# A change to a kernel

A Trainium2 kernel in raw Bass. Each change is traced through the code before it is run; then its result is given, and at the end why.

## The inputs

From the reference program:

~~~python
D_MODEL = 1024
BATCH = 1
SEQ = 1024
DEPTH = 2
N_A_LAYERS = DEPTH // 2
N_B_LAYERS = DEPTH - N_A_LAYERS
M_HEADS = 4
M_V_DIM = D_MODEL // M_HEADS
M_QK_DIM = M_V_DIM // 2
M_CHUNK = 128
GATE_CAP = 15.0
M_IN_DIM = 2 * M_HEADS * M_QK_DIM + 2 * D_MODEL + 2 * M_HEADS
A_HEADS = 16
A_KV_HEADS = 4
A_GROUP = A_HEADS // A_KV_HEADS
A_HEAD_DIM = 64
WINDOW = 128
ROPE_DIM = A_HEAD_DIM // 4
ROPE_THETA = 500000.0
D_FF = 4 * D_MODEL
DEEPNORM_ALPHA = (2 * DEPTH) ** 0.25
DEEPNORM_BETA = (8 * DEPTH) ** -0.25
LN_EPS = 1e-5
RMS_EPS = 1e-6
N_MOD = 6
kernel_name = "yoco_mlstm_swa_sink_hybrid"
F32 = jnp.float32
_drawn_inputs = setup_inputs
def setup_inputs(seed: int = 0) -> dict:
    key = jax.random.key(seed)
    ks = jax.random.split(key, 24)
    nrm = jax.random.normal
    D = D_MODEL
    kv_dim = A_KV_HEADS * A_HEAD_DIM
    x = nrm(ks[0], (BATCH, SEQ, D), F32)
    c = nrm(ks[1], (BATCH, D), F32)
    offsets = jax.random.randint(ks[2], (BATCH, 1), 0, 1024, dtype=jnp.int32)
    positions = offsets + jnp.arange(SEQ, dtype=jnp.int32)[None, :]
    ada_w = nrm(ks[3], (DEPTH, D, N_MOD * D), F32) * (0.1 * D ** -0.5)
    ada_b = nrm(ks[4], (DEPTH, N_MOD * D), F32) * 0.01
    kv_ada_w = nrm(ks[5], (D, 2 * D), F32) * (0.1 * D ** -0.5)
    kv_ada_b = nrm(ks[6], (2 * D,), F32) * 0.01
    a_w_in = nrm(ks[7], (N_A_LAYERS, D, M_IN_DIM), F32) * D ** -0.5
    b_i = nrm(ks[8], (N_A_LAYERS, M_HEADS), F32) * 0.01
    b_f = jnp.linspace(3.0, 6.0, M_HEADS, dtype=F32)[None, :] + nrm(ks[9], (N_A_LAYERS, M_HEADS), F32) * 0.01
    a_b_gates = jnp.concatenate([b_i, b_f], axis=-1)
    a_norm_w = 1.0 + 0.02 * nrm(ks[10], (N_A_LAYERS, D), F32)
    a_w_out = nrm(ks[11], (N_A_LAYERS, D, D), F32) * (D ** -0.5 * DEEPNORM_BETA)
    w_k = nrm(ks[12], (D, kv_dim), F32) * D ** -0.5
    w_v = nrm(ks[13], (D, kv_dim), F32) * (D ** -0.5 * DEEPNORM_BETA)
    w_kv = jnp.concatenate([w_k, w_v], axis=-1)
    b_w_q = nrm(ks[14], (N_B_LAYERS, D, A_HEADS * A_HEAD_DIM), F32) * D ** -0.5
    b_sinks = nrm(ks[15], (N_B_LAYERS, A_HEADS), F32) * 0.5
    b_w_o = nrm(ks[16], (N_B_LAYERS, A_HEADS * A_HEAD_DIM, D), F32) * ((A_HEADS * A_HEAD_DIM) ** -0.5 * DEEPNORM_BETA)
    mlp_w_up = nrm(ks[17], (DEPTH, D, D_FF), F32) * D ** -0.5
    mlp_w_down = nrm(ks[18], (DEPTH, D_FF, D), F32) * (D_FF ** -0.5 * DEEPNORM_BETA)
    ln_g = 1.0 + 0.02 * nrm(ks[19], (2 * DEPTH, D), F32)
    ln_b = 0.02 * nrm(ks[20], (2 * DEPTH, D), F32)
    return {"x": x, "c": c, "positions": positions, "ada_w": ada_w, "ada_b": ada_b,
            "kv_ada_w": kv_ada_w, "kv_ada_b": kv_ada_b, "a_w_in": a_w_in, "a_b_gates": a_b_gates,
            "a_norm_w": a_norm_w, "a_w_out": a_w_out, "w_kv": w_kv, "b_w_q": b_w_q,
            "b_sinks": b_sinks, "b_w_o": b_w_o, "mlp_w_up": mlp_w_up, "mlp_w_down": mlp_w_down,
            "ln_g": ln_g, "ln_b": ln_b}
def setup_inputs(seed=0):
    import zlib
    import numpy as np
    out = dict(_drawn_inputs(seed))
    spreads = {}
    factors = {'ada_b': 4.497,
     'kv_ada_w': 4.989,
     'kv_ada_b': 30.505,
     'a_norm_w': 26.567,
     'b_sinks': 38.656}
    for name, (base, spread) in spreads.items():
        noise = np.random.default_rng([zlib.crc32(name.encode()), seed]).standard_normal(out[name].shape)
        drawn = base * np.exp(spread * noise) if base else spread * noise
        out[name] = __import__('jax').numpy.asarray(drawn.astype(out[name].dtype))
    for name, factor in factors.items():
        out[name] = (out[name] * factor).astype(out[name].dtype)
    return out
~~~

## The kernel

This version passes the check below. Parts that the changes do not touch are left out, as marked.

~~~python
import math
from contextlib import ExitStack
import numpy as np
import concourse.bass as bass
from concourse import mybir
F32 = mybir.dt.float32
F32R = mybir.dt.float32r
I32 = mybir.dt.int32
ALU = mybir.AluOpType
ACT = mybir.ActivationFunctionType
P = 128
S = 1024
D = 1024
DFF = 4 * D
T = S // P
K = D // P
HALF = 512
H = 4
DV = D // H
HC = H * T
# ... lines 21 to 23 left out
HD = 64
GROUP = 4
ROT = HD // 4
# ... lines 27 to 36 left out
SC_M0, SH_M0, G_M0, SH_F0, SC_F0, G_F0, SH_KV, SC_KV, SH_M1, SC_M1, G_M1, SH_F1, SC_F1, G_F1 = range(14)
NVEC = 14
# ... lines 39 to 46 left out
RING = 3
# ... lines 48 to 65 left out
    before = [x for x in range(w) if slot_of(x) == slot_of(w)]
# ... lines 67 to 73 left out
def load_order():
    out = []
    def ada(v, ks=range(K)):
# ... lines 77 to 109 left out
ORDER = load_order()
NUMBER = {x: n for n, x in enumerate(ORDER)}
LOADS_MLP0, LOADS_MLP1 = NUMBER["w", W_MLP0 + 4], NUMBER["w", W_MLP1 + 4]
N_LOADS = len(ORDER)
# ... lines 114 to 179 left out
def build(nc, stream, early, xt, x, consts, out):
    ctx = ExitStack()
    def sb(name, shape, dt=F32, where=ctx):
        return where.enter_context(nc.sbuf_tensor(name, shape, dt))
    def sem(name):
        return ctx.enter_context(nc.semaphore(name))
    with ctx:
# ... lines 187 to 194 left out
        stage = sb("stage", [P, 2, D])
        scratch = sb("scratch", [P, 2, HALF])
        acc = sb("acc", [P, D])
        mods = sb("mods", [P, NVEC, K])
        mulv = sb("mulv", [P, 5, K])
        addv = sb("addv", [P, 5, K])
        fcols = sb("fcols", [P, 7, K])
        ident = sb("ident", [P, P])
        ones = sb("ones", [P, 1])
        cs = sb("cs", [P, 2, K])
# ... lines 205 to 207 left out
        neghalf = sb("neghalf", [P, H])
# ... lines 209 to 213 left out
        gate_row = sb("gate_row", [P, H * (DV + 1)])
        with ExitStack() as a:
            negm = sb("negm", [HC, P], where=a)
            winter = sb("winter", [HC, P], where=a)
            cols = sb("cols", [P, 5, HC], where=a)
# ... lines 219 to 236 left out
        with ExitStack() as a:
            probst = sb("probst", [P, 2, HALF], where=a)
# ... lines 239 to 255 left out
        ps = ctx.enter_context(nc.psum_tensor("ps", [P, 8, HALF], F32))
        M = RING
        X = RING + 1
        rows_dram = nc.dram_tensor("rows_dram", (2, HC, P), F32, kind="Internal").ap()
        resid_dram = nc.dram_tensor("resid_dram", (T, P, D), F32, kind="Internal").ap()
# ... lines 261 to 266 stand in the diff
        loads_used = sem("loads_used")
        scaled = sem("scaled")
        hi_ready = sem("hi_ready")
        released = sem("released")
# ... lines 271 to 278 left out
        sum_done = sem("sum_done")
        sum_read = sem("sum_read")
# ... lines 281 to 345 left out
        def early_chunk(vec, k):
            return (early_place if vec else aux)[:, k * D:(k + 1) * D]
        class Steps:
            def __init__(self, eng, s):
                self.eng, self.sem, self.n = eng, s, 0
            def mark(self, ins):
                ins.then_inc(self.sem, 1)
                self.n += 1
                self.eng.wait_ge(self.sem, self.n)
        def wait_evac(eng, g, i=0, per=0):
# ... lines 356 to 359 left out
            eng.wait_ge(s, count[before] + 1 + per * i)
# ... lines 361 to 374 left out
        def loaded(eng, n, i=0, per=0):
            eng.wait_ge(stage_loaded[n % 2], 16 * (n // 2 + 1) + 8 * per * i)
        block = ctx.enter_context(nc.Block())
        @block.sync
        def _(sp):
            sp.dma_start(cs[:, 0, :], consts["c"]).then_inc(c_in, 16)
            for vec in range(2):
# ... lines 382 to 389 stand in the diff
                    sp.wait_ge(loads_used, 2 * i + (b - 1))
                    sp.dma_start(stage[:, b, :], stream[2 * i + b]).then_inc(stage_loaded[b], 16)
            for t in range(T):
                sp.wait_ge(final_ready, t + 1)
                sp.dma_start(out[t * P:(t + 1) * P, :], resid[:, t, 0:D]).then_inc(stored, 16)
            sp.wait_ge(stored, 16 * T)
        @block.gpsimd
        def _(pool):
            step = Steps(pool, pool_step)
            pool.wait_ge(gate_v, 11)
            pool.wait_ge(gate_e, 7)
            for w, src in enumerate((negm, winter)):
                pool.dma_start(rows_dram[w], src[:]).then_inc(rows_out, 16)
            pool.wait_ge(rows_out, 32)
            def chunk_rows(w, c, dst, landed):
                src = rows_dram[w].rearrange("(h t) n -> t h n", t=T)[c]
                pool.dma_start(dst, src.partition_broadcast(P)).then_inc(landed, 16)
# ... lines 407 to 418 left out
            for c in range(T):
# ... lines 420 to 422 left out
                pool.tensor_tensor(mean, mean, neghalf[:], ALU.pow).then_inc(rms_ready, 1)
# ... lines 424 to 463 left out
            for dst, src in ((lnrows[:, 1, :], "ln_g"), (acc[:], "ln_b")):
                pool.dma_start(dst, consts[src][1].partition_broadcast(P)).then_inc(rows_in, 16)
            pool.wait_ge(rows_in, 64)
            pool.tensor_scalar(lnrows[:, 1, :], lnrows[:, 1, :], ALPHA, None, ALU.mult)
            pool.tensor_scalar(acc[:], acc[:], ALPHA, None, ALU.mult).then_inc(rows_ready, 1)
# ... lines 469 to 495 left out
        def _(act):
            act.dma_start(mods[:], consts["mod_bias"]).then_inc(mod_bias_in, 16)
            for dst, name in ((ident[:], "ident"), (fcols[:], "fcols"),
                              (pair_sum[:], "pair_sum"), (gw[:], "gate_w")):
                act.dma_start(dst, consts[name]).then_inc(consts_in, 16)
            act.dma_start(gt[:, 0, :], consts["gate_b"].partition_broadcast(P)).then_inc(consts_in, 16)
            act.wait_ge(c_in, 16)
            act.activation(cs[:, 1, :], cs[:, 0, :], ACT.Exp, scale=-1.0).then_inc(gate_e, 1)
            def split(n, w, i=0, per=0):
                if is_scaled(w):
                    act.wait_ge(scaled, SCALED_BEFORE[n] + 1 + 4 * i)
                else:
                    loaded(act, n, i, per)
                former = former_in_slot(w)
                if former is not None:
                    if early_release(former):
                        act.wait_ge(released, early_release(former))
                    else:
                        act.wait_ge(group_done, groups_through(former) + 24 * i)
                act.activation(whi[:, slot_of(w), :], stage[:, n % 2, :], ACT.Copy).then_inc(hi_ready, 1)
# ... lines 516 to 524 stand in the diff
                act.wait_ge(u_made, k + 1)
                act.wait_ge(u_made_by_act, k + 1)
                act.activation(uhi[:, k, :], resid[:, k, 0:S], ACT.Copy).then_inc(u_hi, 1)
            act.wait_ge(consts_in, 80)
            act.activation(gws[:, :, 0:8], gw[:], ACT.Copy).then_inc(gate_e, 1)
            splits(2, 3)
# ... lines 531 to 539 left out
            splits(4, 5, 6)
            act.wait_ge(gate_m, 1)
            act.activation(scratch[0:16], ps[0:16, X:X + 2, :], ACT.Copy).then_inc(gate_e, 1)
# ... lines 543 to 549 left out
            splits(7)
            evac_qk(2)
            splits(8)
            evac_qk(3)
            splits(9)
            evac_qk(4)
            splits(10)
# ... lines 557 to 613 left out
            def make_u(event, t, mul, add):
                cut = slice(t * P, (t + 1) * P)
# ... lines 616 to 625 left out
            def make_gate_row(g):
                for half in range(2):
                    act.wait_ge(group_done, g + half + 1)
                    act.activation(gate_row[:, half * HALF:(half + 1) * HALF], ps[:, (g + half) % RING, :],
                                   ACT.Identity, bias=ones[:, 0:1]).then_inc(act_evac, 1)
# ... lines 631 to 658 left out
            def mlp_up(first, w0, load0, h0, i=0, per=0):
                for u in range(8):
                    f, half = UP[u]
                    cut = slice(half * HALF, (half + 1) * HALF)
                    act.wait_ge(group_done, first + u + 1 + 24 * i)
                    act.activation(h_whole[:, f, cut], ps[:, (first + u) % RING, :], ACT.Relu).then_inc(act_evac, 1)
                    act.wait_ge(relu_sq, h0 + u + 1 + 8 * i)
                    act.activation(hhi[:, f, cut], h_whole[:, f, cut], ACT.Copy).then_inc(h_hi, 1)
# ... lines 667 to 684 left out
            def evac_kt(t):
                act.wait_ge(kt_done, t + 1)
                act.activation(kt[:, :, t * P:(t + 1) * P],
                               ps[:, M, 0:2 * P].rearrange("p (m n) -> p m n", m=2), ACT.Copy).then_inc(kt_evac, 1)
# ... lines 689 to 704 left out
            def exps(n):
                p, r = n // 2, n % 2
                lo, small, dst = P if p % T == 0 else 0, att[:, p % 2], probs_of(n)
# ... lines 708 to 722 left out
            def out_hi(p):
# ... lines 724 to 727 left out
                act.activation(uhi[:, 4 * m:4 * m + 4, b * P:(b + 1) * P],
                               ps[:, X + 3, :].rearrange("p (k n) -> p k n", k=4), ACT.Copy).then_inc(at_hi, 1)
# ... lines 730 to 736 left out
            for p in range(PAIRS):
# ... lines 738 to 746 left out
                splits(*LATE.get(p, ()))
            splits(114, 115)
            for t in range(T):
# ... lines 750 to 752 left out
                if t == 4:
                    splits(116, 117)
                if t >= LAG:
                    make_u(TR_LN2, t - LAG, mulv[:, 4, :], addv[:, 4, :])
            for t in range(T - LAG, T):
                make_u(TR_LN2, t, mulv[:, 4, :], addv[:, 4, :])
# ... lines 759 to 764 left out
        def _(v):
            step = Steps(v, dve_step)
            v.memset(ones[:], 1.0).then_inc(gate_v, 1)
            v.wait_ge(gate_e, 1)
            v.wait_ge(c_in, 16)
            step.mark(v.tensor_scalar(cs[:, 1, :], cs[:, 1, :], 1.0, None, ALU.add))
            step.mark(v.reciprocal(cs[:, 1, :], cs[:, 1, :]))
            step.mark(v.tensor_tensor(cs[:, 0, :], cs[:, 0, :], cs[:, 1, :], ALU.mult))
            def ada(n, k, i=0, per=0):
                loaded(v, n, i, per)
                if k == 0:
                    ins = v.tensor_scalar(acc[:], stage[:, n % 2, :], cs[:, 0, 0:1], None, ALU.mult)
                else:
                    v.wait_ge(loads_used, n + per * i)
                    ins = v.scalar_tensor_tensor(acc[:], stage[:, n % 2, :], cs[:, 0, k:k + 1], acc[:],
                                                 ALU.mult, ALU.add)
                ins.then_inc(loads_used, 1)
# ... lines 782 to 791 stand in the diff
                if is_scaled(w):
                    loaded(v, n, i, per)
                    src = stage[:, n % 2, :]
                    gate = gate_row[:, 0:D]
                    if W_OUT <= w < W_MLP0 or W_OP <= w < W_MLP1:
                        nh = (w - W_OUT if w < W_MLP0 else w - W_OP) // 4
                        src = src.rearrange("p (k n) -> p k n", k=2)
                        gate = gate[:, nh * HALF:(nh + 1) * HALF].unsqueeze(1).to_broadcast([P, 2, HALF])
                    v.tensor_tensor(src, src, gate, ALU.mult).then_inc(scaled, 1)
            def low(n, w, i=0, per=0):
                v.wait_ge(hi_ready, WEIGHTS_BEFORE[n] + 1 + 8 * i)
                v.tensor_tensor(wlo[:, slot_of(w), :], stage[:, n % 2, :], fr(whi[:, slot_of(w), :]),
                                ALU.subtract).then_inc(loads_used, 1)
            def preps(*blocks):
                for w in blocks:
# ... lines 807 to 813 stand in the diff
                    return
                step.mark(v.tensor_tensor(addv[:, j, :], mulv[:, j, :], fcols[:, 3 + ln, :], ALU.mult))
                step.mark(v.tensor_tensor(addv[:, j, :], addv[:, j, :], mods[:, sh, :], ALU.add))
                step.mark(v.tensor_tensor(mulv[:, j, :], mulv[:, j, :], fcols[:, ln, :], ALU.mult))
            def first_u(k):
                v.wait_ge(xt_in[k], 16)
                v.tensor_scalar(resid[:, k, 0:HALF], resid[:, k, 0:HALF], mulv[:, 0, k:k + 1], addv[:, 0, k:k + 1],
                                ALU.mult, ALU.add).then_inc(u_made, 1)
# ... lines 822 to 855 stand in the diff
            v.wait_ge(gate_m, 2)
            v.tensor_tensor(gt[:, 1, :].rearrange("p (g t) -> p g t", t=T),
                            ps[:, M, 0:T * 8].rearrange("p (t g) -> p g t", g=8),
                            gt[:, 0, :].rearrange("p (g t) -> p g t", t=T), ALU.add).then_inc(gate_v, 1)
# ... lines 860 to 872 left out
            preps(7)
# ... lines 874 to 876 left out
            step.mark(v.tensor_copy(row[:, 0:2, :], ps[0:HC, M, 0:2 * P].rearrange("p (a n) -> p a n", a=2)))
# ... lines 878 to 881 left out
            preps(8)
# ... lines 883 to 886 left out
            step.mark(v.tensor_copy(gt[0:1, 3, :], ps[0:1, M, 0:2 * HC]))
            step.mark(v.tensor_tensor(sums, ends, sums, ALU.add))
            for h in range(H):
                part = slice(h * T, (h + 1) * T)
# ... lines 891 to 906 left out
            v.tensor_copy(cols[:], ps[:, M, 0:5 * HC].rearrange("p (a n) -> p a n", a=5)).then_inc(gate_v, 1)
# ... lines 908 to 910 left out
            def evac_v(nh, t):
                g = FIRST["v"] + T * nh + t
                v.wait_ge(group_done, g + 1)
                dst = resid[:, t, :].rearrange("p (h n) -> p h n", h=H)[:, 2 * nh:2 * nh + 2, 0:DV]
                v.tensor_copy(dst, ps[:, g % RING, :].rearrange("p (h n) -> p h n", h=2)).then_inc(dve_evac, 1)
# ... lines 916 to 940 left out
            def apply_gate(nh, t):
# ... lines 942 to 944 left out
                part = two_heads(t, nh)
                e = e.rearrange("p (h n) -> p h n", h=2)
                v.scalar_tensor_tensor(part, e, 1.0, part, ALU.add, ALU.mult).then_inc(gated, 1)
# ... lines 948 to 950 left out
            def take_raw(c, pair):
# ... lines 952 to 954 left out
                v.tensor_copy(r[:, 2 * pair:2 * pair + 2], ps[:, X + 2:X + 4, DV])
                v.tensor_copy(two_heads(c, pair), ps[:, X + 2:X + 4, 0:DV]).then_inc(raw_ready, 1)
            def update(c, h):
                if c < T - 1:
                    v.wait_ge(state_done, H * c + h + 1)
                    v.scalar_tensor_tensor(cstate[:, h, :], cstate[:, h, :],
                                           cols[:, 4, h * T + c:h * T + c + 1],
                                           ps[:, M, 0:DV + 1], ALU.mult, ALU.add).then_inc(c_updated, 1)
            for c in range(T):
# ... lines 964 to 974 left out
                step.mark(v.tensor_tensor(r, r, cols[:, 3, :].rearrange("p (h t) -> p h t", t=T)[:, :, c],
# ... lines 976 to 984 left out
                if c in (2, 4):
                    preps(19 + c // 2)
                if c == T - 1:
                    preps(22, 23)
                update(c, 3)
# ... lines 990 to 996 stand in the diff
                last.then_inc(diag_ready, 1)
            def gate_row_made(name):
                v.wait_ge(act_evac, ACT_BEFORE[FIRST[name] + 2])
            def take_u(event, t, mul, add):
                cut = slice(t * P, (t + 1) * P)
                v.wait_ge(tr_done, 2 * (event + t) + 2)
                for k in range(4):
                    src = ps[:, X + 2 * (t % 2) + 1, k * P:(k + 1) * P]
                    if add is None:
                        last = v.tensor_scalar(u_whole[:, 4 + k, cut], src, mul[:, 4 + k:5 + k], None, ALU.mult)
                    else:
                        last = v.tensor_scalar(u_whole[:, 4 + k, cut], src, mul[:, 4 + k:5 + k],
                                               add[:, 4 + k:5 + k], ALU.mult, ALU.add)
                last.then_inc(tr_taken[1], 1)
            def make_lo(event, t):
                for j in range(2):
                    v.wait_ge(ut_hi, 2 * (event + t) + j + 1)
                    cut = slice(t * P, (t + 1) * P)
                    v.tensor_tensor(ulo[:, 4 * j:4 * j + 4, cut], u_whole[:, 4 * j:4 * j + 4, cut],
                                    fr(uhi[:, 4 * j:4 * j + 4, cut]), ALU.subtract).then_inc(ut_ready, 1)
            take_mod(G_F0)
            diagonal(G_M0)
            for t in range(T):
                if t == 4:
                    gate_row_made("gm0")
                    preps(24, 25)
                if t == T - 2:
                    preps(26, 27)
# ... lines 1025 to 1041 left out
            def add_out(g, t, nh, alpha):
                v.wait_ge(group_done, g + 1)
                dst = resid[:, t, nh * HALF:(nh + 1) * HALF]
# ... lines 1045 to 1095 left out
            def mlp_chunk(first, w0, load0, h0, i=0, per=0, with_ada=False, tail=None, residual=None):
                for u in range(8):
                    f, half = UP[u]
                    cut = slice(half * HALF, (half + 1) * HALF)
                    q = h_whole[:, f, cut]
# ... lines 1101 to 1103 left out
                    if w < N_W:
                        scale(load0 + u, w, i, per)
                    v.wait_ge(h_hi, h0 + u + 1 + 8 * i)
                    v.tensor_tensor(hlo[:, f, cut], q, fr(hhi[:, f, cut]), ALU.subtract).then_inc(h_ready, 1)
                    if w < N_W:
                        low(load0 + u, w, i, per)
# ... lines 1110 to 1112 left out
                for d in range(16):
# ... lines 1114 to 1117 left out
                    v.wait_ge(h_written, before + (t + 1 if residual else T))
                    v.wait_ge(group_done, g + 1 + 24 * i)
                    v.wait_ge(dve_evac, DVE_BEFORE[g] - 15 + 16 * i)
                    dst = resid[:, t, nh * HALF:(nh + 1) * HALF]
# ... lines 1122 to 1128 stand in the diff
                    if tail and nh == 1:
                        v.wait_ge(dve_evac, DVE_BEFORE[g] + 1)
                        tail(t)
            end = CHUNKS - 1
# ... lines 1133 to 1137 left out
            modulation(2, SC_KV, SH_KV, ln=1)
            modulation(3, SC_M1, SH_M1, ln=1)
            modulation(4, SC_F1, SH_F1, ln=2)
            def tail_kv(t):
                if t == T - 1:
                    preps(98, 99)
                norm(1, t)
                if t >= LAG:
                    take_u(TR_KV, t - LAG, mulv[:, 2, :], addv[:, 2, :])
# ... lines 1147 to 1150 left out
            for t in range(T - LAG, T):
                take_u(TR_KV, t, mulv[:, 2, :], addv[:, 2, :])
# ... lines 1153 to 1156 left out
            def rotate(src, dst, heads, t):
                def table(a, n):
                    return rope[:, t, a:a + n].unsqueeze(1).to_broadcast([P, heads, n])
                part = rtmp[:, :, 0:heads, :]
                step.mark(v.tensor_copy(dst, src))
                v.tensor_tensor(part[:, 1, :, 0:RH], src[:, :, RH:ROT], table(ROT, RH), ALU.mult)
                step.mark(v.tensor_tensor(part[:, 1, :, RH:ROT], src[:, :, 0:RH], table(ROT + RH, RH), ALU.mult))
                ins = v.tensor_tensor(part[:, 0], src[:, :, 0:ROT], table(0, ROT), ALU.mult)
                ins.then_inc(dve_evac, 1)
            def finish_rotation(dst, heads):
                part = rtmp[:, :, 0:heads, :]
                v.tensor_tensor(dst[:, :, 0:ROT], part[:, 0], part[:, 1], ALU.add).then_inc(roped, 1)
            for t in range(T):
# ... lines 1170 to 1178 left out
                dst = probs[:, t % 2, 0, :].rearrange("p (h d) -> p h d", d=HD)
# ... lines 1180 to 1193 left out
            def rotate_q(nh, t):
# ... lines 1195 to 1197 left out
                dst = resid[:, t, nh * HALF:(nh + 1) * HALF].rearrange("p (h d) -> p h d", d=HD)
# ... lines 1199 to 1220 left out
            def totals(n):
                p, cut = n // 2, slice(n % 2 * GROUP, (n % 2 + 1) * GROUP)
# ... lines 1223 to 1225 left out
                v.reciprocal(small[:, 5, cut], small[:, 5, cut]).then_inc(den_ready, 1)
            def out_lo(p):
                m, b = p // T, p % T
                cut = slice(b * P, (b + 1) * P)
                v.wait_ge(at_hi, p + 1)
                v.tensor_tensor(ulo[:, 4 * m:4 * m + 4, cut], ps[:, X + 3, :].rearrange("p (k n) -> p k n", k=4),
                                fr(uhi[:, 4 * m:4 * m + 4, cut]), ALU.subtract).then_inc(at_ready, 1)
            def affine_kv(t):
# ... lines 1234 to 1236 left out
                v.tensor_tensor(resid[:, t, 0:D], resid[:, t, 0:D], acc[:], ALU.add).then_inc(h_written, 1)
# ... lines 1238 to 1274 left out
            for t in range(T):
# ... lines 1276 to 1279 left out
                if t == 4:
                    gate_row_made("gf1")
                    preps(116, 117)
                if t >= LAG:
                    take_u(TR_LN2, t - LAG, mulv[:, 4, :], addv[:, 4, :])
# ... lines 1285 to 1287 left out
            for t in range(T - LAG, T):
                take_u(TR_LN2, t, mulv[:, 4, :], addv[:, 4, :])
# ... lines 1290 to 1307 left out
        def _(pe):
            def product(dst, left_hi, left_lo, right_hi, right_lo, start, stop):
                pe.matmul(dst, left_hi, right_hi, start=start, stop=False)
                pe.matmul(dst, left_hi, right_lo, start=False, stop=False)
                return pe.matmul(dst, left_lo, right_hi, start=False, stop=stop)
# ... lines 1313 to 1334 stand in the diff
                    wait_evac(pe, g + half)
                    for k in range(4):
                        last = pe.matmul(ps[:, (g + half) % RING, k * P:(k + 1) * P],
                                         ones[:, 0:1].to_broadcast([P, P]),
                                         acc[:, (4 * half + k) * P:(4 * half + k + 1) * P], start=True, stop=True)
                    last.then_inc(group_done, 1)
            def by_token(g, w0, t, part=(0, 1, 2, 3)):
                for j in part:
                    w = w0 + j
                    if t == 0:
                        need(w)
# ... lines 1346 to 1348 left out
                    for kk in range(2):
                        k = 2 * j + kk
                        cut, col = slice(t * P, (t + 1) * P), slice(kk * HALF, (kk + 1) * HALF)
                        last = product(ps[:, g % RING, :], uhi[:, k, cut], ulo[:, k, cut], whi[:, s, col],
# ... lines 1353 to 1355 left out
                if part[-1] == 3:
                    last.then_inc(group_done, 1)
            def last_two(g, w0):
                for n in range(2):
                    wait_evac(pe, g + n)
                for j in range(4):
                    s = slot_of(w0 + j)
                    for n in range(2):
                        cut = slice((T - 2 + n) * P, (T - 1 + n) * P)
                        for kk in range(2):
                            k, col = 2 * j + kk, slice(kk * HALF, (kk + 1) * HALF)
                            last = product(ps[:, (g + n) % RING, :], uhi[:, k, cut], ulo[:, k, cut], whi[:, s, col],
# ... lines 1368 to 1372 left out
            def transpose_tile(event, t, src, by_pairs=False):
                for j in range(2):
                    n = 2 * (event + t) + j
                    if n >= 4:
                        pe.wait_ge(tr_taken[j], n // 2 - 1)
                    for k in range(4):
                        at = k // 2 * HALF + j * DV + k % 2 * P if by_pairs else (4 * j + k) * P
# ... lines 1380 to 1394 stand in the diff
                                       start=(k == 0), stop=(k == K - 1))
                        if k == K - 1:
                            last.then_inc(group_done, 1)
            def qk_head(n, halves=(0, 1)):
                need(n)
                for half in halves:
                    g = FIRST["qk"] + 2 * n + half
                    wait_evac(pe, g)
                    cut = slice(half * HALF, (half + 1) * HALF)
                    s = slot_of(n)
                    for k in range(K):
                        col = slice(k * P, (k + 1) * P)
                        last = product(ps[:, g % RING, :], whi[:, s, col], wlo[:, s, col], uhi[:, k, cut],
                                       ulo[:, k, cut], start=(k == 0), stop=(k == K - 1))
# ... lines 1409 to 1415 stand in the diff
                for k in range(K):
                    pe.matmul(ps[0:16, X + half, :], gws[:, k, :], uhi[:, k, cut], start=(k == 0), stop=False)
                    last = pe.matmul(ps[0:16, X + half, :], gws[:, k, :], ulo[:, k, cut], start=False,
                                     stop=(k == K - 1))
# ... lines 1420 to 1422 left out
            for t in range(T):
                last = pe.matmul(ps[:, M, t * 8:(t + 1) * 8], scratch[0:16, t // 4, t % 4 * P:(t % 4 + 1) * P],
# ... lines 1425 to 1428 left out
            for j in range(2):
                last = pe.transpose(ps[0:HC, M, j * P:(j + 1) * P], gt[:, 1, j * HC:(j + 1) * HC], ident[:])
# ... lines 1431 to 1434 left out
            for j, r in enumerate((2, 4)):
                last = pe.matmul(ps[0:1, M, j * HC:(j + 1) * HC], row[:, r, P - 1:P], ident[0:HC, 0:HC],
# ... lines 1437 to 1440 left out
            pe.matmul(ps[0:HC, M, 0:1], gt[0:1, 2, HC:2 * HC], ones[0:1, 0:1], start=True,
# ... lines 1442 to 1444 left out
            for j, src in enumerate((row[:, 3, :], winter[:], row[:, 5, :], row[:, 6, :])):
                pe.transpose(ps[:, M, j * HC:(j + 1) * HC], src, ident[0:HC, 0:HC])
            pe.matmul(ps[:, M, 4 * HC:5 * HC], winter[:, P - 1:P].to_broadcast([HC, P]), ident[0:HC, 0:HC],
# ... lines 1448 to 1467 left out
            for nh in range(2):
                for t in range(T):
                    g = FIRST["v"] + T * nh + t
                    by_token(g, W_V + 4 * nh, t)
                    if nh == 1 and t == 0:
                        sum_vector(SH_F0)
# ... lines 1474 to 1476 left out
            sum_vector(SC_F0)
            def numerators(c, pair):
# ... lines 1479 to 1482 left out
                for h in (2 * pair, 2 * pair + 1):
                    val = resid[:, c, h * (DV + 1):(h + 1) * (DV + 1)]
                    last = pe.matmul(ps[:, X + 2 + h % 2, 0:DV + 1], qk[:, c, (H + h) * P:(H + h + 1) * P], val,
                                     start=True, stop=(c == 0))
                    if c:
                        pe.wait_ge(c_updated, H * (c - 1) + h + 1)
                        last = pe.matmul(ps[:, X + 2 + h % 2, 0:DV + 1], qk[:, c, h * P:(h + 1) * P],
                                         cstate[:, h, :], start=False, stop=True)
                    last.then_inc(num_done, 1)
            def state(c, h):
                if c < T - 1:
# ... lines 1494 to 1497 left out
                    pe.matmul(ps[:, M, 0:DV + 1], ktok[:, c % 2, h, :], val, start=True,
                              stop=True).then_inc(state_done, 1)
            for c in range(T):
                if c + 1 < T:
                    scores_and_keys(c + 1)
# ... lines 1503 to 1509 stand in the diff
                by_token(FIRST["o0"] + c, W_O, c, part=(2,))
                state(c, 2)
                by_token(FIRST["o0"] + c, W_O, c, part=(3,))
                state(c, 3)
            for t in range(T):
# ... lines 1515 to 1518 left out
                if t == 0:
                    pe.wait_ge(c_updated, H * (T - 1))
                    sum_vector(G_F0)
# ... lines 1522 to 1535 left out
            def second_half(name, gate, n, w0, ln, event, vec=None):
                for t in range(T):
                    g = half_group(name, t)
                    by_token(g, w0, t)
                    if t == 0 and vec:
                        sum_vector(vec)
# ... lines 1542 to 1546 left out
            def mlp_chunk(first, w0, load0, h0, i=0, per=0, with_ada=False, tail=None, head=None):
                for u in range(8):
                    f, half = UP[u]
                    g = first + u
                    if half == 0:
                        pe.wait_ge(loads_used, load0 + (CHUNK_LOADS.index(f) + 1 if f >= 2 else 0) + per * i)
                    pe.wait_ge(ut_ready, 2 * ((TR_LN0 if w0 < W_KV else TR_LN2) + T // 2 * (half + 1)))
                    wait_evac(pe, g, i, 16 if ENGINES[g - RING] == "D" else 8)
                    cut = slice(half * HALF, (half + 1) * HALF)
                    for k in range(K):
                        col = slice(k * P, (k + 1) * P)
                        last = product(ps[:, g % RING, :], whi[:, f % 2, col], wlo[:, f % 2, col],
                                       uhi[:, k, cut], ulo[:, k, cut], start=(k == 0), stop=(k == K - 1))
# ... lines 1560 to 1562 left out
                pe.wait_ge(loads_used, load0 + CHUNK_LOADS.index(7) + 1 + per * i)
                for d in range(16):
# ... lines 1565 to 1569 left out
                    cut, col = slice(t * P, (t + 1) * P), slice(nh * HALF, (nh + 1) * HALF)
                    for f in range(4):
                        last = product(ps[:, g % RING, :], hhi[:, f, cut], hlo[:, f, cut], whi[:, 2 + f, col],
                                       wlo[:, 2 + f, col], start=(f == 0), stop=(f == 3))
                    last.then_inc(group_done, 1)
                    if with_ada and d == 11:
                        sum_vector(SC_KV, i, load0 + 15, per)
# ... lines 1577 to 1583 left out
                      tail=lambda t: normed(TR_KV, 1, t))
            normed(TR_KV, 1, T - 2)
            def k_transposed(t):
                pe.wait_ge(roped, t + 1)
# ... lines 1588 to 1594 stand in the diff
            def q_input(t):
                pe.wait_ge(xhat_ready, T + t + 1)
                transpose_tile(TR_Q, t, resid[:, t, :])
            for t in range(T):
# ... lines 1599 to 1611 left out
            def query(nh, t, part=(0, 1, 2, 3)):
                pe.wait_ge(ut_ready, 2 * (TR_Q + t) + 2)
                by_token(QUERY_GROUP["q", nh, t], W_Q + 4 * nh, t, part)
# ... lines 1615 to 1622 left out
            def make_scores(p, half):
# ... lines 1624 to 1628 left out
                for gg in range(2):
                    g = 2 * half + gg
                    for r in range(2):
                        part, at = slice(r * HD, (r + 1) * HD), gg * 2 * P
# ... lines 1633 to 1700 left out
def arrange(inputs):
    f = {k: np.asarray(a) for k, a in inputs.items()}
    ada = [f["ada_w"][0].reshape(K, P, 6, D), f["kv_ada_w"].reshape(K, P, 2, D), f["ada_w"][1].reshape(K, P, 6, D)]
# ... lines 1704 to 1715 left out
    blocks = [up_blocks(a_in[:, 0:2 * nq]), half_blocks(a_in[:, 2 * nq:2 * nq + D]),
# ... lines 1717 to 1723 left out
    blocks = np.concatenate(blocks)
    stream = np.empty((N_LOADS, P, D), np.float32)
    for n, x in enumerate(ORDER):
        stream[n] = blocks[x[1]] if x[0] == "w" else ada[where[x[1]][0]][x[2], :, where[x[1]][1]]
# ... lines 1728 to 1760 left out
~~~

## The check

Each version is built for the chip and then run in the instruction-level simulator with its race detector on. The run must end, and the outputs must be finite and agree with the reference within bounds. A version can fail by a data race, a semaphore race, a deadlock, NaN or inf, wrong values, a read of memory that it has not written, or a refusal by the build. The simulator fills memory that was never written with NaN and refuses most reads of bytes that still belong to an earlier tile.

## Change 1, to the kernel above

~~~diff
--- before.py
+++ after.py
@@ -261,6 +261,7 @@
         stage_loaded = [sem("stage_loaded0"), sem("stage_loaded1")]
         early_in = [[sem(f"early_in{vec}_{k}") for k in range(K)] for vec in range(2)]
         mod_bias_in = sem("mod_bias_in")
+        shift_sums = sem("shift_sums")
         first_mod = sem("first_mod")
         u_made_by_act = sem("u_made_by_act")
         early_sum = sem("early_sum")
@@ -382,8 +383,9 @@
                 for k in range(K):
                     sp.dma_start(early_chunk(vec, k),
                                  early[2 * vec + k // 4][:, k % 4 * D:(k % 4 + 1) * D]).then_inc(early_in[vec][k], 16)
-                sp.dma_start(stage[:, vec, :], stream[vec]).then_inc(stage_loaded[vec], 16)
             for k in range(K):
+                if k < 2:
+                    sp.dma_start(stage[:, k, :], stream[k]).then_inc(stage_loaded[k], 16)
                 sp.dma_start(resid[:, k, 0:S], xt[k]).then_inc(xt_in[k], 16)
             with sp.Fori(1, N_LOADS // 2) as i:
                 for b in range(2):
@@ -516,9 +518,11 @@
             def splits(*blocks):
                 for w in blocks:
                     split(NUMBER["w", w], w)
-            splits(0, 1)
-            act.wait_ge(first_mod, 1)
+            splits(0)
             for k in range(K):
+                if k == 1:
+                    splits(1)
+                act.wait_ge(first_mod, 1 if k < 2 else 2)
                 act.wait_ge(xt_in[k], 16)
                 act.activation(resid[:, k, HALF:S], resid[:, k, HALF:S], ACT.Identity, scale=mulv[:, 0, k:k + 1],
                                bias=addv[:, 0, k:k + 1]).then_inc(u_made_by_act, 1)
@@ -782,10 +786,10 @@
             def adas(vec, ks=range(K)):
                 for k in ks:
                     if k == 0 and vec:
-                        v.wait_ge(sum_done, vec)
+                        v.wait_ge(sum_done, vec - 1)
                     ada(NUMBER["ada", vec, k], k)
             def take_mod(vec, i=0):
-                v.wait_ge(sum_done, vec + 1 + i)
+                v.wait_ge(sum_done, (vec if vec else 1) + i)
                 dst = mods[:, vec + i, :]
                 v.tensor_tensor(dst, ps[:, M, 0:K], dst, ALU.add).then_inc(sum_read, 1)
             def scale(n, w, i=0, per=0):
@@ -807,7 +811,7 @@
                     scale(NUMBER["w", w], w)
                     low(NUMBER["w", w], w)
             def modulation(j, sc, sh, ln=None, inv=1.0):
-                v.wait_ge(sum_read, max(sc, sh) + 1)
+                v.wait_ge(sum_read, max(sc, sh))
                 step.mark(v.tensor_scalar(mulv[:, j, :], mods[:, sc, :], 1.0, inv, ALU.add, ALU.mult))
                 if ln is None:
                     step.mark(v.tensor_copy(addv[:, j, :], mods[:, sh, :]))
@@ -822,34 +826,45 @@
             def first_low(k):
                 v.wait_ge(u_hi, k + 1)
                 v.tensor_tensor(ulo[:, k, :], resid[:, k, 0:S], fr(uhi[:, k, :]), ALU.subtract).then_inc(u_ready, 1)
-            def take_early(vec):
-                bank, dst = (M, X)[vec], mods[:, vec, :]
-                v.wait_ge(sum_done, vec + 1)
-                step.mark(v.tensor_tensor(dst, ps[:, bank, 0:K], dst, ALU.add))
-                v.tensor_tensor(dst, ps[:, bank, K:2 * K], dst, ALU.add).then_inc(sum_read, 1)
-            for vec, total in ((SC_M0, acc[:]), (SH_M0, gate_row[:, 0:D])):
-                for k in range(K - 1):
-                    v.wait_ge(early_in[vec][k], 16)
-                    if k == 0:
-                        ins = v.tensor_scalar(total, early_chunk(vec, k), cs[:, 0, 0:1], None, ALU.mult)
-                    else:
-                        v.wait_ge(early_sum, (K - 1) * vec + k)
-                        ins = v.scalar_tensor_tensor(total, early_chunk(vec, k), cs[:, 0, k:k + 1], total,
-                                                     ALU.mult, ALU.add)
-                    ins.then_inc(early_sum, 1)
-                    if vec and k == 2:
-                        preps(0)
+            def early_part(vec, k, cut=slice(0, D)):
+                total = (acc[:], gate_row[:])[vec][:, cut]
+                v.wait_ge(early_in[vec][k], 16)
+                if k == 0:
+                    ins = v.tensor_scalar(total, early_chunk(vec, k)[:, cut], cs[:, 0, 0:1], None, ALU.mult)
+                else:
+                    v.wait_ge(early_sum, K * vec + k)
+                    ins = v.scalar_tensor_tensor(total, early_chunk(vec, k)[:, cut], cs[:, 0, k:k + 1], total,
+                                                 ALU.mult, ALU.add)
+                ins.then_inc(early_sum, 1)
+            for k in range(K):
+                early_part(SC_M0, k)
+            for k in range(4):
+                early_part(SH_M0, k)
             v.wait_ge(mod_bias_in, 16)
-            take_early(SC_M0)
-            preps(1)
-            take_early(SH_M0)
-            modulation(0, SC_M0, SH_M0)
-            v.memset(neghalf[:], -0.5).then_inc(first_mod, 1)
+            take_mod(SC_M0)
+            v.wait_ge(sum_read, 1)
+            step.mark(v.tensor_scalar(mulv[:, 0, :], mods[:, SC_M0, :], 1.0, None, ALU.add))
+            for k in range(4, K - 1):
+                early_part(SH_M0, k)
+            for half in range(2):
+                early_part(SH_M0, K - 1, slice(half * HALF, (half + 1) * HALF))
+            def take_shift(part, cols):
+                v.wait_ge(shift_sums, part + 1)
+                v.tensor_tensor(addv[:, 0, cols], ps[:, X + part, cols], mods[:, SH_M0, cols],
+                                ALU.add).then_inc(first_mod, 1)
+            take_shift(0, slice(0, 2))
+            v.wait_ge(first_mod, 1)
             first_u(0)
+            preps(0)
+            first_u(1)
+            take_shift(1, slice(2, K))
+            v.wait_ge(first_mod, 2)
             for k in range(K):
-                if k + 1 < K:
-                    first_u(k + 1)
                 first_low(k)
+                if k == 0:
+                    preps(1)
+                if k + 2 < K:
+                    first_u(k + 2)
             v.wait_ge(gate_e, 2)
             v.tensor_tensor(gws[:, :, 8:16], gw[:], fr(gws[:, :, 0:8]), ALU.subtract).then_inc(gate_v, 1)
             preps(2, 3, 4, 5, 6)
@@ -990,7 +1005,7 @@
             apply_gate(0, T - 1)
             step.mark(v.tensor_scalar(fcols[:, 6, :], fcols[:, 6, :], 0.5, None, ALU.mult))
             def diagonal(vec):
-                v.wait_ge(sum_read, vec + 1)
+                v.wait_ge(sum_read, vec)
                 for k in range(K):
                     last = v.tensor_scalar(acc[:, k * P:(k + 1) * P], ident[:], mods[:, vec, k:k + 1], None,
                                            ALU.mult)
@@ -1122,7 +1137,7 @@
                     v.tensor_tensor(dst, ps[:, g % RING, :], dst, ALU.add).then_inc(dve_evac, 1)
                     if with_ada and 1 <= d <= K:
                         if d == 1:
-                            v.wait_ge(sum_done, SC_KV + i)
+                            v.wait_ge(sum_done, SC_KV - 1 + i)
                         ada(load0 + 8 + d - 1, d - 1, i, per)
                     if with_ada and d == 14:
                         take_mod(SC_KV, i)
@@ -1313,22 +1328,20 @@
             def need(w):
                 pe.wait_ge(loads_used, NUMBER["w", w] + 1)
             def sum_vector(vec, i=0, load=None, per=0):
-                pe.wait_ge(loads_used, (NUMBER["ada", vec, K - 1] if load is None else load) + 1 + per * i)
-                pe.wait_ge(sum_read, vec + i)
+                if vec == SC_M0:
+                    pe.wait_ge(early_sum, K)
+                else:
+                    pe.wait_ge(loads_used, (NUMBER["ada", vec, K - 1] if load is None else load) + 1 + per * i)
+                    pe.wait_ge(sum_read, vec - 1 + i)
                 for k in range(K):
                     last = pe.matmul(ps[:, M, k:k + 1], acc[:, k * P:(k + 1) * P], ones[:, 0:1], start=True, stop=True)
                 last.then_inc(sum_done, 1)
-            def sum_early(vec):
-                bank, total = (M, X)[vec], (acc, gate_row)[vec]
-                pe.wait_ge(early_sum, (K - 1) * (vec + 1))
-                for k in range(K):
-                    pe.matmul(ps[:, bank, k:k + 1], total[:, k * P:(k + 1) * P], ones[:, 0:1], start=True, stop=True)
-                pe.wait_ge(early_in[vec][K - 1], 16)
-                chunk = early_chunk(vec, K - 1)
-                for k in range(K):
-                    last = pe.matmul(ps[:, bank, K + k:K + k + 1], chunk[:, k * P:(k + 1) * P], cs[:, 0, K - 1:K],
-                                     start=True, stop=True)
-                last.then_inc(sum_done, 1)
+            def sum_shift(part, blocks):
+                for k in blocks:
+                    pe.wait_ge(early_sum, 2 * K + (0 if k < K // 2 else 1))
+                    last = pe.matmul(ps[:, X + part, k:k + 1], gate_row[:, k * P:(k + 1) * P], ones[:, 0:1], start=True,
+                                     stop=True)
+                last.then_inc(shift_sums, 1)
             def build_row(g, n):
                 pe.wait_ge(diag_ready, n)
                 for half in range(2):
@@ -1380,15 +1393,16 @@
                         last = pe.transpose(ps[:, X + n % 4, k * P:(k + 1) * P], src[:, at:at + P], ident[:])
                     last.then_inc(tr_done, 1)
             pe.wait_ge(gate_v, 1)
-            sum_early(SC_M0)
-            sum_early(SH_M0)
+            sum_vector(SC_M0)
+            sum_shift(0, range(2))
+            sum_shift(1, range(2, K))
             def first_groups():
-                need(0)
-                need(1)
                 for k in range(K):
                     pe.wait_ge(u_ready, k + 1)
                     for g in range(RING):
                         n, half = divmod(g, 2)
+                        if k == 0 and half == 0:
+                            need(n)
                         cut, col = slice(half * HALF, (half + 1) * HALF), slice(k * P, (k + 1) * P)
                         s = slot_of(n)
                         last = product(ps[:, g, :], whi[:, s, col], wlo[:, s, col], uhi[:, k, cut], ulo[:, k, cut],
@@ -1409,7 +1423,7 @@
                     last.then_inc(group_done, 1)
             first_groups()
             pe.wait_ge(consts_in, 80)
-            pe.wait_ge(sum_read, 2)
+            pe.wait_ge(first_mod, 2)
             pe.wait_ge(gate_v, 2)
             for half in range(2):
                 cut = slice(half * HALF, (half + 1) * HALF)
@@ -1503,7 +1517,7 @@
                 numerators(c, 0)
                 by_token(FIRST["o0"] + c, W_O, c, part=(0, 1))
                 if c == 0:
-                    pe.wait_ge(sum_read, SC_F0 + 1)
+                    pe.wait_ge(sum_read, SC_F0)
                 state(c, 0)
                 numerators(c, 1)
                 state(c, 1)
@@ -1588,7 +1602,7 @@
                 if t:
                     pe.wait_ge(kt_evac, t)
                 else:
-                    pe.wait_ge(sum_read, NVEC)
+                    pe.wait_ge(sum_read, NVEC - 1)
                 for m in range(2):
                     last = pe.transpose(ps[:, M, m * P:(m + 1) * P], probs[:, t % 2, 0, m * P:(m + 1) * P], ident[:])
                 last.then_inc(kt_done, 1)
~~~

### Trace

1. The hunks in order.
   - A new semaphore `shift_sums`.
   - SP: the loads of `stage[:, 0/1, :]` move behind all 16 early chunks and interleave with `xt`.
   - ACT: `splits(0)`, then `splits(1)` at k = 1; the wait is `first_mod` 1 for k < 2, else 2.
   - `adas` and `take_mod`: `sum_done` counts drop by one.
   - `modulation`: `sum_read` count drops by one.
   - DVE start: `take_early` goes, and `early_part`, a split last chunk and `take_shift` arrive. These touch `acc`, `gate_row`, `mods`, `mulv`, `addv` and banks M, X, X+1. The statement `v.memset(neghalf[:], -0.5).then_inc(first_mod, 1)` is deleted.
   - `diagonal` and the ada wait in `mlp_chunk`: one less.
   - PE: `sum_early` becomes `sum_vector(SC_M0)` plus two `sum_shift` calls; `need` moves inside `first_groups`.
   - PE gate wait: `sum_read` 2 becomes `first_mod` 2.
   - The waits at c == 0 and in `k_transposed`: one less.

2. SP. Does the later stage load starve anyone? `stage_loaded[0]` and `[1]` each still receive 16 from streams 0 and 1 before the `Fori` starts at i = 1. The first loop trip waits `loads_used >= 1` for b = 0, which `low` of block 0 supplies. SP waits on nothing before that. It closes.

3. DVE early sums. `early_sum` reaches 8 after SC_M0, since k waits for k. SH_M0 k = 0 has no wait and writes `gate_row`; k = 4 waits 12 and k = 6 waits 14, leaving 15. Both halves of k = 7 wait `K + 7 = 15`, and the increments give 16 and 17. Could 16 be met by the second half? Both come from the DVE, whose queue is strict FIFO by the Trainium skill's PSUM page, so 16 belongs to the first half. PE blocks 0 to 3 wait 16 and read columns 0 to 511, while the second half writes 512 to 1023, which is disjoint. Blocks 4 to 7 wait 17. It closes.

4. SC_M0 sum. PE waits `early_sum >= 8`, writes `ps[:, M, 0:8]` and raises `sum_done` to 1. `take_mod(0)` waits `(vec if vec else 1)` = 1, adds to `mods[:, 0, :]` after `mod_bias_in` 16, and raises `sum_read` to 1. The DVE waits `sum_read` 1 before reading `mods`. `mulv[:, 0, :]` is marked and waited for. The same-engine read-after-write is covered by semaphores.

5. Shift banks. RING = 3, so M = 3, X = 4. `sum_shift(0)` writes bank 4 columns 0:2, and `sum_shift(1)` writes bank 5 columns 2:8. Does the DVE's read of bank 4 collide with PE's write to bank 5? The banks differ, so there is no collision. `take_shift(1)` waits `shift_sums` 2. PE's gate products reuse banks 4 and 5 only after `first_mod >= 2`, meaning both reads finished. All operands are fp32, and the DVE takes one PSUM input and one SBUF input, which is legal.

6. Shift values. `take_shift(0)` writes `addv[:, 0, 0:2]` and raises `first_mod` to 1. ACT for k = 0 and 1 uses only those columns. ACT for k = 2 to 7 waits 2. The DVE's `first_u(0)` and `first_u(1)` follow its wait for 1; `first_u(2)` follows its wait for 2. `mulv` preceded both. It closes.

7. Is there a cycle among DVE, ACT and PE?
   - ACT: split 0 gives `hi_ready` 1. It then waits `first_mod` 1, writes its half of k = 0, waits `u_made` 1 and gives `u_hi` 1. At k = 1 it does split 1, giving `hi_ready` 2.
   - DVE: `first_u(0)`, `preps(0)` (needs `hi_ready` 1), `first_u(1)`, `take_shift(1)`, `first_low(0)` (needs `u_hi` 1), `preps(1)` (needs `hi_ready` 2), `first_u(2)`.
   - ACT k = 2 needs `u_made` 3, which `first_u(2)` gives. At the end `first_low(7)` needs `u_hi` 8 and `u_made` 8 came at k = 5.
   - PE: `sum_shift(1)` precedes `first_groups`, so the DVE is not held by `u_ready`. At k = 0, g = 0 needs block 0, and g = 2 (n = 1, half 0) needs block 1, given by `preps(1)` after `u_ready` 1.

   There is no cycle.

8. Renumbering. For vec >= 2, the sum count is now 1 + (vec - 1) = vec. For vec = 2, PE waits `sum_read` 1, `take_mod` waits `sum_done` 2, and `adas` waits `sum_done` 1 before overwriting `acc`. For vec = 4, `modulation` waits `max(sc, sh)` = 4, the count after the read of vec 4. In the loop, SC_KV + i = 7 + i: the ada waits `sum_done` 6 + i, PE waits `sum_read` 6 + i, and `take_mod` waits 7 + i. For the last vector, 13, the total is 13 = `NVEC - 1` in `k_transposed`. `diagonal(vec)` waits vec. It closes.

9. Early places. The placement of `early_place` and `aux` is in left-out lines. PE no longer reads the chunks. Their DVE readers all precede `first_mod` 1, and `preps(0)` now comes after them. Nothing printed conflicts.

10. The deleted statement. The old line did two things: it raised `first_mod` and it wrote `neghalf`. The first job went to `take_shift`. Who does the second? `neghalf = sb("neghalf", [P, H])` is a separate allocation in the outer context. The added lines contain no write to `neghalf`, and the diff lists every added line. The only printed write was the deleted one. A second writer in unchanged left-out lines would have made the old memset redundant; none is printed.

11. The reader remains: Pool runs `pool.tensor_tensor(mean, mean, neghalf[:], ALU.pow).then_inc(rms_ready, 1)` for each c in `range(T)`. At c = 0 the exponent operand is all 128 x 4 values of a buffer nobody filled. The check fills such memory with NaN, so `mean ** NaN` is NaN instead of the reciprocal root. That `mean` signals `rms_ready`, the mLSTM normalisation factor, and on through the heads into `resid` and the output. No semaphore is missing, because `rms_ready` still rises and the kernel does not hang. The event is the same on every schedule.

12. Weighing. The semaphore renumbering, the banks and the start-up order close in steps 2 to 8. The one fault found is the lost initialisation of `neghalf`, certain on every schedule unless an unseen line writes it. It could be named as a read of unwritten memory. In this kernel without tile pools, though, the buffer reads as a NaN fill, so the first thing expected to show is NaN out of the first Pool `pow`. The forecast is NaN on the way, with the unwritten-read label as the near alternative.

Verdict before the run: it produces NaN or inf (chance of passing: 5 in 100).

### Result

The version read memory that it had not written, or went out of bounds.

~~~text
RuntimeError: Attempt to read data for sbuf tensor neghalf (id: 26) accessed memory that's uninitialized
~~~

## Trying a fix

Steps 10 and 11 found this: the message's `neghalf` (id 26) is the buffer whose only printed write, the -0.5 memset, was deleted, and Pool's `ALU.pow` reads it. A DVE write before a `gate_v` increment counted by Pool's wait for 11 must return.

~~~diff
--- before.py
+++ after.py
@@ -867,4 +867,5 @@
                     first_u(k + 2)
             v.wait_ge(gate_e, 2)
+            step.mark(v.memset(neghalf[:], -0.5))
             v.tensor_tensor(gws[:, :, 8:16], gw[:], fr(gws[:, :, 0:8]), ALU.subtract).then_inc(gate_v, 1)
             preps(2, 3, 4, 5, 6)
~~~

The memset fills all of `neghalf`, and the DVE waits for it before the `gws` subtraction raises `gate_v`; Pool waits for `gate_v` 11 before its first `pow`. `first_mod` keeps its two increments, and `step` counts its own extra mark. What remains is a fault that the stop hid, such as a `sum_read` or `sum_done` count in a left-out line that was not lowered. The printed counts agree, so a pass is likely. Chance of passing: 88 in 100.

The patched version passed the check.

The run confirms that writing `neghalf` on the DVE clears the refusal and that the check finds no second fault; the patched version was not run on a chip. The patch cures the fault and keeps all of change 1. `step.mark` also holds the DVE until the memset is done, though the `gws` subtraction does not read it. Only four `gate_v` increments are printed, so that Pool's wait for 11 counts the `gws` one rests on left-out lines; the pass supports it. The try's "must return" is too strong: any write ordered before Pool's first `pow` would do, for instance a Pool memset of `neghalf` that Pool waits for before it.

## Why change 1 failed

The deciding rule comes from the check and its message: most reads of SBUF bytes that no instruction has written are refused, Pool's read of `neghalf` among them, whatever semaphores order them. Before the change, the DVE memset came early in the program, ahead of the later `gate_v` increments that Pool awaits, so the exponent was in place by then.

A chip would be harmed: by the code, the exponent would be whatever SBUF held, so `mean` would be undefined. That outcome is not run.

The trace in hindsight. The trace had the cause right, but not the predicted symptom: the run stopped at the read itself, before any NaN result. Steps 10 and 11 decided it, by asking who inherits each job of the deleted memset and finding the remaining reader.

Step 11, "so `mean ** NaN` is NaN", is false as the event: the message shows the read refused. Its "`rms_ready` still rises" fails with it, if the refused read is the Pool `pow` at c = 0, the only printed reader: the run stopped there, before that increment. On the same reading, the spread that step 11 describes, through the heads into `resid` and the output, did not happen either. Step 12, "the buffer reads as a NaN fill, so the first thing expected to show is NaN", is false for the same reason; the label it called "the near alternative" was the result. Step 3's "SH_M0 k = 0 has no wait" is true of `early_sum` alone: `early_part` first waits for `early_in[1][0]` to reach 16. Its conclusion is not touched.

The result settles step 10's doubt about a writer in left-out lines: there was none before the read. Step 9 rested on the left-out placement of `early_place` and `aux`. The patched version, which keeps all of change 1, supports steps 2 to 9 in the simulator.

To carry over. When a change deletes an instruction that fills a buffer, even if its semaphore increment is moved elsewhere, check separately who now writes that buffer, and find every remaining reader. In this checker a never-written SBUF operand is in most cases, as in Pool's `tensor_tensor` here, refused at the read, before any NaN can spread.
